# mLSTM decay weights: the stabiliser row goes through DRAM and the causal mask moves to GpSimd

A Trainium2 kernel in Tile, reviewed for correctness before it was run.

## The reference

~~~python
import jax, jax.numpy as jnp
from jax import lax
import numpy as np
D_MODEL = 1024
BATCH = 1
SEQ = 1024
DEPTH = 1
MLA_HEADS = 8
MLA_Q_LORA = 384
MLA_KV_LORA = 256
MLA_NOPE = 64
MLA_ROPE = 32
MLA_V = 64
MLA_W = MLA_HEADS * MLA_V
ROPE_THETA = 10000.0
Q_BLOCK = 128
MLSTM_HEADS = 4
MLSTM_DH = 128
MLSTM_W = MLSTM_HEADS * MLSTM_DH
MLSTM_CHUNK = 64
CONV_WIDTH = 5
D_FF = 4 * D_MODEL
NORM_EPS = 1e-6
IN_SPLITS = (MLA_Q_LORA, MLA_KV_LORA, MLA_ROPE, MLSTM_W, MLSTM_W, MLSTM_W, MLSTM_W, 4 * MLSTM_HEADS, D_MODEL, D_MODEL)
IN_COLS = MLA_Q_LORA + MLA_KV_LORA + MLA_ROPE + 4 * MLSTM_W + 4 * MLSTM_HEADS + 2 * D_MODEL
kernel_name = "hybrid_mla_mlstm_gated_block"
def rmsnorm(x, g):
    xf = x.astype(jnp.float32)
    y = xf * lax.rsqrt(jnp.mean(xf * xf, axis=-1, keepdims=True) + NORM_EPS)
    return (y * g.astype(jnp.float32)).astype(x.dtype)
def split_cols(h):
    outs, off = [], 0
    for w in IN_SPLITS:
        outs.append(h[..., off:off + w])
        off += w
    return outs
def rope_tables(positions):
    inv_freq = ROPE_THETA ** (-jnp.arange(0, MLA_ROPE, 2, dtype=jnp.float32) / MLA_ROPE)
    ang = positions.astype(jnp.float32)[..., None] * inv_freq
    return jnp.cos(ang), jnp.sin(ang)
def apply_rope(x, cos, sin):
    xf = x.astype(jnp.float32)
    half = xf.shape[-1] // 2
    x1, x2 = xf[..., :half], xf[..., half:]
    return jnp.concatenate([x1 * cos - x2 * sin, x2 * cos + x1 * sin], axis=-1).astype(x.dtype)
def mla_attention(q_nope, q_rope, k_nope, k_rope, v):
    B, S, H, _ = q_nope.shape
    nb = S // Q_BLOCK
    scale = (MLA_NOPE + MLA_ROPE) ** -0.5
    qn = q_nope.reshape(B, nb, Q_BLOCK, H, MLA_NOPE).swapaxes(0, 1)
    qr = q_rope.reshape(B, nb, Q_BLOCK, H, MLA_ROPE).swapaxes(0, 1)
    kn = k_nope.astype(jnp.float32)
    kr = k_rope.astype(jnp.float32)
    vf = v.astype(jnp.float32)
    def block(args):
        qn_b, qr_b = args
        s = (jnp.einsum('bqhd,bkhd->bhqk', qn_b.astype(jnp.float32), kn)
             + jnp.einsum('bqhd,bkd->bhqk', qr_b.astype(jnp.float32), kr))
        p = jax.nn.softmax(s * scale, axis=-1)
        return jnp.einsum('bhqk,bkhd->bqhd', p, vf)
    o = lax.map(block, (qn, qr))
    return o.swapaxes(0, 1).reshape(B, S, H * MLA_V).astype(v.dtype)
def mla_branch(c_q, c_kv, k_rope_raw, cos, sin, q_norm_g, w_uq, kv_norm_g, w_ukv):
    B, S, _ = c_q.shape
    q = (rmsnorm(c_q, q_norm_g) @ w_uq).reshape(B, S, MLA_HEADS, MLA_NOPE + MLA_ROPE)
    q_nope = q[..., :MLA_NOPE]
    q_rope = apply_rope(q[..., MLA_NOPE:], cos[:, :, None, :], sin[:, :, None, :])
    k_rope = apply_rope(k_rope_raw, cos, sin)
    kv = (rmsnorm(c_kv, kv_norm_g) @ w_ukv).reshape(B, S, MLA_HEADS, MLA_NOPE + MLA_V)
    k_nope, v = kv[..., :MLA_NOPE], kv[..., MLA_NOPE:]
    return mla_attention(q_nope, q_rope, k_nope, k_rope, v)
def mlstm_chunkwise(q, k, v, i_pre, f_pre):
    B, H, S, DK = q.shape
    DV = v.shape[-1]
    L = MLSTM_CHUNK
    NC = S // L
    qc = q.astype(jnp.float32).reshape(B, H, NC, L, DK)
    kc = k.astype(jnp.float32).reshape(B, H, NC, L, DK) * (DK ** -0.5)
    vc = v.astype(jnp.float32).reshape(B, H, NC, L, DV)
    log_f = jax.nn.log_sigmoid(f_pre.astype(jnp.float32)).reshape(B, H, NC, L)
    log_i = i_pre.astype(jnp.float32).reshape(B, H, NC, L)
    b = jnp.cumsum(log_f, axis=-1)
    b_last = b[..., -1]
    w_end = b_last[..., None] - b + log_i
    def step(carry, inp):
        C, n, m = carry
        k_c, v_c, w_c, bl = inp
        m_new = jnp.maximum(bl + m, jnp.max(w_c, axis=-1))
        decay = jnp.exp(bl + m - m_new)
        w = jnp.exp(w_c - m_new[..., None])
        C_new = decay[..., None, None] * C + jnp.einsum('bhl,bhlk,bhlv->bhkv', w, k_c, v_c)
        n_new = decay[..., None] * n + jnp.einsum('bhl,bhlk->bhk', w, k_c)
        return (C_new, n_new, m_new), (C, n, m)
    init = (jnp.zeros((B, H, DK, DV), jnp.float32), jnp.zeros((B, H, DK), jnp.float32),
            jnp.zeros((B, H), jnp.float32))
    xs = (jnp.moveaxis(kc, 2, 0), jnp.moveaxis(vc, 2, 0), jnp.moveaxis(w_end, 2, 0), jnp.moveaxis(b_last, 2, 0))
    _, (C_prev, n_prev, m_prev) = lax.scan(step, init, xs)
    C_prev = jnp.moveaxis(C_prev, 0, 2)
    n_prev = jnp.moveaxis(n_prev, 0, 2)
    m_prev = jnp.moveaxis(m_prev, 0, 2)
    mask = jnp.tril(jnp.ones((L, L), dtype=bool))
    D = jnp.where(mask, b[..., :, None] - b[..., None, :] + log_i[..., None, :], -jnp.inf)
    inter_log = b + m_prev[..., None]
    m_t = jnp.maximum(inter_log, jnp.max(D, axis=-1))
    inter_w = jnp.exp(inter_log - m_t)
    qk = jnp.einsum('bhctd,bhcsd->bhcts', qc, kc) * jnp.exp(D - m_t[..., None])
    num = inter_w[..., None] * jnp.einsum('bhctk,bhckv->bhctv', qc, C_prev) + jnp.einsum('bhcts,bhcsv->bhctv', qk, vc)
    den = inter_w * jnp.einsum('bhctk,bhck->bhct', qc, n_prev) + jnp.sum(qk, axis=-1)
    h = num / jnp.maximum(jnp.abs(den), jnp.exp(-m_t))[..., None]
    return h.reshape(B, H, S, DV)
def mlstm_branch(mq, mk, mv, mo, mgates, conv_w, conv_b, ig_b, fg_b, out_norm_g):
    B, S, _ = mq.shape
    qk = jnp.concatenate([mq, mk], axis=-1)
    qk = lax.conv_general_dilated(qk, conv_w, window_strides=(1,),
                                  padding=[(CONV_WIDTH // 2, CONV_WIDTH // 2)],
                                  dimension_numbers=('NWC', 'WIO', 'NWC'),
                                  feature_group_count=2 * MLSTM_W) + conv_b
    qk = jax.nn.silu(qk)
    def heads(t):
        return t.reshape(B, S, MLSTM_HEADS, MLSTM_DH).transpose(0, 2, 1, 3)
    q, k, v = heads(qk[..., :MLSTM_W]), heads(qk[..., MLSTM_W:]), heads(mv)
    g = mgates.reshape(B, S, 2, 2, MLSTM_HEADS)
    i_pre = (g[:, :, :, 0, :] + ig_b).transpose(2, 0, 3, 1)
    f_pre = (g[:, :, :, 1, :] + fg_b).transpose(2, 0, 3, 1)
    h_fwd = mlstm_chunkwise(q, k, v, i_pre[0], f_pre[0])
    h_bwd = jnp.flip(mlstm_chunkwise(jnp.flip(q, 2), jnp.flip(k, 2), jnp.flip(v, 2),
                                     jnp.flip(i_pre[1], -1), jnp.flip(f_pre[1], -1)), 2)
    h = h_fwd + h_bwd
    h = h * lax.rsqrt(jnp.mean(h * h, axis=-1, keepdims=True) + NORM_EPS)
    h = h.transpose(0, 2, 1, 3).reshape(B, S, MLSTM_W) * out_norm_g.astype(jnp.float32)
    return (h * jax.nn.sigmoid(mo.astype(jnp.float32))).astype(mq.dtype)
def setup_inputs(seed: int = 0) -> dict:
    key = jax.random.key(seed)
    ks = jax.random.split(key, 24)
    def nrm(k, shape, fan_in):
        return jax.random.normal(k, shape, jnp.float32) * (fan_in ** -0.5)
    def gain(k, shape):
        return 1.0 + 0.02 * jax.random.normal(k, shape, jnp.float32)
    x = jax.random.normal(ks[0], (BATCH, SEQ, D_MODEL), jnp.float32)
    offset = jax.random.randint(ks[1], (BATCH, 1), 0, 1024, dtype=jnp.int32)
    positions = jnp.arange(SEQ, dtype=jnp.int32)[None, :] + offset
    fgate_base = jnp.linspace(3.0, 6.0, MLSTM_HEADS, dtype=jnp.float32)
    return {
        "x": x,
        "positions": positions,
        "norm_mix_g": gain(ks[2], (DEPTH, D_MODEL)),
        "w_in": nrm(ks[3], (DEPTH, D_MODEL, IN_COLS), D_MODEL),
        "mla_q_norm_g": gain(ks[4], (DEPTH, MLA_Q_LORA)),
        "mla_w_uq": nrm(ks[5], (DEPTH, MLA_Q_LORA, MLA_HEADS * (MLA_NOPE + MLA_ROPE)), MLA_Q_LORA),
        "mla_kv_norm_g": gain(ks[6], (DEPTH, MLA_KV_LORA)),
        "mla_w_ukv": nrm(ks[7], (DEPTH, MLA_KV_LORA, MLA_HEADS * (MLA_NOPE + MLA_V)), MLA_KV_LORA),
        "mlstm_conv_w": nrm(ks[8], (DEPTH, CONV_WIDTH, 1, 2 * MLSTM_W), CONV_WIDTH),
        "mlstm_conv_b": 0.02 * jax.random.normal(ks[9], (DEPTH, 2 * MLSTM_W), jnp.float32),
        "mlstm_igate_b": 0.1 * jax.random.normal(ks[10], (DEPTH, 2, MLSTM_HEADS), jnp.float32),
        "mlstm_fgate_b": fgate_base + 0.1 * jax.random.normal(ks[11], (DEPTH, 2, MLSTM_HEADS), jnp.float32),
        "mlstm_out_norm_g": gain(ks[12], (DEPTH, MLSTM_W)),
        "w_branch_mla": nrm(ks[13], (DEPTH, MLA_W, D_MODEL), MLA_W),
        "w_branch_mlstm": nrm(ks[14], (DEPTH, MLSTM_W, D_MODEL), MLSTM_W),
        "w_out": nrm(ks[15], (DEPTH, D_MODEL, D_MODEL), D_MODEL),
        "norm_mlp_g": gain(ks[16], (DEPTH, D_MODEL)),
        "w_mlp_up": nrm(ks[17], (DEPTH, D_MODEL, D_FF), D_MODEL),
        "w_mlp_down": nrm(ks[18], (DEPTH, D_FF, D_MODEL), D_FF),
        "norm_final_g": gain(ks[19], (D_MODEL,)),
    }
def reference(x, positions, norm_mix_g, w_in, mla_q_norm_g, mla_w_uq, mla_kv_norm_g, mla_w_ukv,
              mlstm_conv_w, mlstm_conv_b, mlstm_igate_b, mlstm_fgate_b, mlstm_out_norm_g,
              w_branch_mla, w_branch_mlstm, w_out, norm_mlp_g, w_mlp_up, w_mlp_down, norm_final_g):
    cos, sin = rope_tables(positions)
    for l in range(DEPTH):
        h = rmsnorm(x, norm_mix_g[l])
        c_q, c_kv, k_rope, mq, mk, mv, mo, mgates, gate_a, gate_b = split_cols(h @ w_in[l])
        y_attn = mla_branch(c_q, c_kv, k_rope, cos, sin, mla_q_norm_g[l], mla_w_uq[l],
                            mla_kv_norm_g[l], mla_w_ukv[l])
        y_mlstm = mlstm_branch(mq, mk, mv, mo, mgates, mlstm_conv_w[l], mlstm_conv_b[l],
                               mlstm_igate_b[l], mlstm_fgate_b[l], mlstm_out_norm_g[l])
        merged = (jax.nn.sigmoid(gate_a) * (y_attn @ w_branch_mla[l])
                  + jax.nn.sigmoid(gate_b) * (y_mlstm @ w_branch_mlstm[l]))
        x = x + merged @ w_out[l]
        u = rmsnorm(x, norm_mlp_g[l]) @ w_mlp_up[l]
        x = x + jnp.square(jax.nn.relu(u)) @ w_mlp_down[l]
    return rmsnorm(x, norm_final_g)
_drawn_inputs = setup_inputs
def setup_inputs(seed=0):
    import zlib
    import numpy as np
    out = dict(_drawn_inputs(seed))
    spreads = {}
    factors = {'norm_mix_g': 5.039,
     'mla_q_norm_g': 8.0,
     'mla_kv_norm_g': 8.0,
     'mlstm_conv_b': 64.0,
     'mlstm_igate_b': 64.0,
     'mlstm_out_norm_g': 37.321,
     'norm_mlp_g': 8.96,
     'norm_final_g': 8.171}
    for name, (base, spread) in spreads.items():
        noise = np.random.default_rng([zlib.crc32(name.encode()), seed]).standard_normal(out[name].shape)
        drawn = base * np.exp(spread * noise) if base else spread * noise
        out[name] = __import__('jax').numpy.asarray(drawn.astype(out[name].dtype))
    for name, factor in factors.items():
        out[name] = (out[name] * factor).astype(out[name].dtype)
    return out
~~~

## The kernel before

This version passed the check below.

Parts that the change does not touch are left out, as marked.

~~~python
import math
from contextlib import ExitStack
import numpy as np
import concourse.bass as bass
import concourse.tile as tile
from concourse import mybir
from concourse.masks import make_identity
from concourse._compat import with_exitstack
F32 = mybir.dt.float32
F32R = mybir.dt.float32r
I32 = mybir.dt.int32
AF = mybir.ActivationFunctionType
ALU = mybir.AluOpType
AX = mybir.AxisListType
PSUM = bass.MemoryType.PSUM
P = 128
S = 1024
D = 1024
NT = S // P
KT = D // P
EPS = 1e-6
QL, KVL, ROPE, NOPE, VD = 384, 256, 32, 64, 64
MH = 8
LH, DH = 4, 128
DFF = 4096
IN_COLS = 4784
OFF_CQ, OFF_CKV, OFF_MQ, OFF_MK, OFF_MV, OFF_MO, OFF_MG, OFF_GA, OFF_GB = (
    0, 384, 672, 1184, 1696, 2208, 2720, 2736, 3760)
SCALE = (NOPE + ROPE) ** -0.5
CSC = 0.25 * DH ** -0.5
NEG = -1.0e30
VW = DH + 2
@with_exitstack
def kernel_body(ctx: ExitStack, tc: tile.TileContext, x, positions, norm_mix_g, w_in, mla_q_norm_g,
# ... lines 35 to 39 left out
    const = ctx.enter_context(tc.tile_pool(name="const", bufs=1))
    sm = ctx.enter_context(tc.tile_pool(name="small", bufs=4))
    sl = ctx.enter_context(tc.tile_pool(name="slots", bufs=NSLOT))
    wp = ctx.enter_context(tc.tile_pool(name="wp", bufs=NWR))
    dr = ctx.enter_context(tc.tile_pool(name="dr", bufs=16, space=bass.MemoryType.DRAM))
    psa = ctx.enter_context(tc.tile_pool(name="psa", bufs=2, space=PSUM))
    psb = ctx.enter_context(tc.tile_pool(name="psb", bufs=4, space=PSUM))
    ctx.enter_context(nc.allow_non_contiguous_dma(reason="weight column blocks"))
    cnt = [0]
    def nm(p):
        cnt[0] += 1
        return f"{p}{cnt[0]}"
    def slot(shape, dt=F32, p="s"):
        return sl.tile(shape, dt, tag="s", name=nm(p))
    def small(shape, dt=F32, tag="m", bufs=4):
        return sm.tile(shape, dt, tag=tag, name=nm("m"), bufs=bufs)
    def bankA(p="a"):
        return psa.tile([P, 1024], F32, tag="A", name=nm(p))
    def bankB(p="b"):
        return psb.tile([P, 512], F32, tag="B", name=nm(p))
    def dump(name, ap, dst):
        if name in dbg:
            nc.sync.dma_start(out=dst(dbg[name]), in_=ap)
    def split(h, l, src, scale=None, eng=None):
        if scale is None:
            nc.scalar.copy(out=h, in_=src)
# ... lines 66 to 70 left out
    class Stream:
# ... lines 72 to 75 left out
        def add(self, key, w, cols, K):
            N = sum(n for _, n in cols)
# ... lines 78 to 82 left out
        def load(self, upto):
            for i in range(self.pos + len(self.raw), min(len(self.plan), upto)):
                ky, segs, kn, N = self.plan[i]
                raw = wp.tile([P, kn, N], F32, tag="wr", name=nm("wr"))
# ... lines 87 to 137 left out
    class Tr:
# ... lines 139 to 150 left out
        def whole(self, half, k):
            return self.h[half][k // 2][:, k % 2, :], self.l[half][k // 2][:, k % 2, :]
        def tile(self, t, k):
            c = slice((t % 4) * P, (t % 4 + 1) * P)
            h, l = self.whole(t // 4, k)
            return h[:, c], l[:, c]
    def nat_mm(ps, tr, t, wts, extra=()):
        n = len(wts)
        for k in range(n):
            xh, xl = tr.tile(t, k)
# ... lines 161 to 188 left out
    HD = NOPE + ROPE
    GROUPS = ((0, 1, 2), (3, 4, 5), (6, 7))
# ... lines 191 to 212 left out
    NF = DFF // P
    xt = [slot([P, 1024], F32, "x") for _ in range(8)]
    def load_x(*ts):
        for t in ts:
            nc.sync.dma_start(out=xt[t], in_=x[0, t * P:(t + 1) * P, :])
    boot = slot([P, 1024], F32, "boot")
    nc.scalar.dma_start(out=boot[0:8, 0:P], in_=norm_mix_g[0].rearrange("(k p) -> k p", p=P))
    load_x(0, 1)
    nc.scalar.dma_start(out=boot[0:8, P:2 * P].bitcast(I32), in_=positions[0].rearrange("(c p) -> c p", p=P))
    w_ml.load(1)
    load_x(2, 3)
    w_ml.load(3)
    load_x(4, 5, 6, 7)
    stage = boot[0:80, 0:P]
    pos_i, pos_f = boot[0:8, P:2 * P].bitcast(I32), boot[0:8, 2 * P:3 * P]
    tri = [boot[:, (3 + d) * P:(4 + d) * P] for d in range(2)]
    gates = boot[:, 5 * P:6 * P].rearrange("p (i d c h) -> p i d c h", i=2, d=2, c=8)
    rr = boot[:, 6 * P:6 * P + 64]
    ident = boot[:, 7 * P:8 * P]
    make_identity(nc, ident)
    identr = const.tile([P, P], F32R, name="identr")
    nc.vector.tensor_copy(out=identr, in_=ident)
    ident = identr.bitcast(F32)
    ones_c = const.tile([P, 1], F32, name="ones_c")
    nc.vector.memset(ones_c, 1.0)
    negm = []
    for d in range(2):
        t = tri[d]
        nc.gpsimd.memset(t, 1.0)
        sgn = 1 if d == 0 else -1
        nc.gpsimd.affine_select(out=t, in_=t, pattern=[[sgn, P]], compare_op=ALU.is_ge, fill=0.0, base=0,
                                channel_multiplier=-sgn)
        r = const.tile([P, P], F32R, name=f"neg{d}")
        nc.vector.tensor_scalar(out=r, in0=t, scalar1=-NEG, scalar2=NEG, op0=ALU.mult, op1=ALU.add)
        negm.append(r)
    mhalf = const.tile([P, 4], F32, name="mhalf")
    nc.gpsimd.memset(mhalf, -0.5)
    def rstd(mean, n):
        t = small([P, 4], tag="rs0")
        nc.gpsimd.tensor_scalar(out=t[:, :n], in0=mean, scalar1=EPS, scalar2=1.0, op0=ALU.add, op1=ALU.mult)
        r = small([P, 4], tag="rs1")
        nc.gpsimd.tensor_tensor(out=r[:, :n], in0=t[:, :n], in1=mhalf[:, :n], op=ALU.pow)
        return r
    vec_rows = [("gmix", norm_mix_g, 8), ("gq", mla_q_norm_g, 3), ("gkv", mla_kv_norm_g, 2),
                ("cb", mlstm_conv_b, 8), ("go", mlstm_out_norm_g, 4), ("gmlp", norm_mlp_g, 8)]
    vo, r0 = {}, 0
    for n, ap, k in vec_rows:
        vo[n] = r0
        r0 += k
    vo["cw"] = r0
    r0 += 40
    bias_bc = const.tile([P, 2, 2, 4], F32, name="bias_bc")
    pv = bankB()
    nc.tensor.transpose(out=pv[:, 0:8], in_=stage[0:8], identity=ident[0:8, 0:8])
    vmix = const.tile([P, 8], F32, name="vmix")
    nc.vector.tensor_copy(out=vmix, in_=pv[:, 0:8])
    vecs = const.tile([P, 80], F32, name="vecs")
    def load_vecs():
        for n, ap, k in vec_rows[1:]:
            nc.sync.dma_start(out=stage[vo[n]:vo[n] + k, :], in_=ap[0].rearrange("(k p) -> k p", p=P))
        nc.sync.dma_start(out=stage[vo["cw"]:r0, :], in_=mlstm_conv_w[0, :, 0, :].rearrange("j (m p) -> (j m) p", p=P))
        nc.sync.dma_start(out=bias_bc[:, 0], in_=mlstm_igate_b.broadcast_to([P, 2, 4]))
        nc.sync.dma_start(out=bias_bc[:, 1], in_=mlstm_fgate_b.broadcast_to([P, 2, 4]))
    def late_vecs():
        pv = bankB()
        nc.tensor.transpose(out=pv[:, 0:r0], in_=stage[0:r0], identity=ident[0:r0, 0:r0])
        nc.vector.tensor_copy(out=vecs[:, 0:r0], in_=pv[:, 0:r0])
        nc.vector.tensor_scalar(out=vecs[:, vo["go"]:vo["go"] + 4], in0=vecs[:, vo["go"]:vo["go"] + 4], scalar1=0.5,
# ... lines 281 to 284 left out
    def norm_x(t):
        ms = small([P, 4], tag="ms")
        jk = slot([P, 1024], F32, "j")
        nc.scalar.activation(out=jk, in_=xt[t], func=AF.Square, scale=1.0 / 32.0, accum_out=ms[:, 0:1])
        r = rstd(ms[:, 0:1], 1)
        if t == 0:
            nc.vector.tensor_scalar(out=xt[t], in0=xt[t], scalar1=r[:, 0:1], scalar2=None, op0=ALU.mult)
        else:
            nc.gpsimd.tensor_scalar(out=xt[t], in0=xt[t], scalar1=r[:, 0:1], scalar2=1.0, op0=ALU.mult, op1=ALU.mult)
    def transpose_x(q):
        half, c = q // 2, slice((q % 2) * 256, (q % 2) * 256 + 256)
        for k2 in range(4):
            if q % 2 == 0:
                xT.alloc(half, k2)
            pb = bankB()
            for i in range(2):
                for j in range(2):
                    nc.tensor.transpose(out=pb[:, (i * 2 + j) * P:(i * 2 + j + 1) * P],
                                        in_=xt[q * 2 + j][:, (k2 * 2 + i) * P:(k2 * 2 + i + 1) * P], identity=ident)
            for i in range(2):
                h, l = xT.whole(half, k2 * 2 + i)
# ... lines 306 to 318 left out
    posT = const.tile([P, 8], F32, name="posT")
    def positions_in():
        nc.gpsimd.tensor_copy(out=pos_f, in_=pos_i)
        pp = bankB()
        nc.tensor.transpose(out=pp[:, 0:8], in_=pos_f, identity=ident[0:8, 0:8])
        nc.vector.tensor_copy(out=posT, in_=pp[:, 0:8])
    rot = {}
    def rotary():
# ... lines 327 to 331 left out
        for i in range(16):
            nc.gpsimd.memset(invt[:, i:i + 1], float(invf[i]))
        ang = ang_s[:, 0:256].rearrange("p (w t i) -> p w t i", w=2, t=8)
        cyc = slot([P, 2, 8, 16])
        for w in range(2):
            nc.vector.tensor_tensor(out=ang[:, w], in0=posT.unsqueeze(2).broadcast_to([P, 8, 16]),
                                    in1=invt.unsqueeze(1).broadcast_to([P, 8, 16]), op=ALU.mult)
            nc.vector.tensor_scalar(out=cyc[:, w], in0=ang[:, w], scalar1=float(np.float32(1 / (2 * math.pi))),
                                    scalar2=0.25 if w == 0 else 0.0, op0=ALU.mult, op1=ALU.add)
        nc.vector.tensor_scalar(out=cyc, in0=cyc, scalar1=12582912.0, scalar2=None, op0=ALU.add)
        nc.vector.tensor_scalar(out=cyc, in0=cyc, scalar1=12582912.0, scalar2=None, op0=ALU.subtract)
# ... lines 343 to 345 left out
        for cc in (c1, c2, c3):
            nc.vector.scalar_tensor_tensor(out=ang, in0=cyc, scalar=-cc, in1=ang, op0=ALU.mult, op1=ALU.add)
        nc.vector.tensor_scalar(out=ang[:, 0], in0=ang[:, 0], scalar1=math.pi / 2, scalar2=None, op0=ALU.add)
        nc.vector.tensor_scalar(out=ang, in0=ang, scalar1=-3.1415925, scalar2=3.1415925, op0=ALU.max, op1=ALU.min)
        nc.scalar.activation(out=cs, in_=ang, func=AF.Sin)
        dump("cs", cs, lambda o: o)
        cos2, sin2 = [tab[:, w * 256:(w + 1) * 256].rearrange("p (t a i) -> p t a i", t=8, a=2) for w in range(2)]
        nc.vector.tensor_copy(out=cos2, in_=cs[:, 0].unsqueeze(2).broadcast_to([P, 8, 2, 16]))
        nc.vector.tensor_scalar(out=sin2[:, :, 0, :], in0=cs[:, 1], scalar1=-1.0, scalar2=None, op0=ALU.mult)
        nc.vector.tensor_copy(out=sin2[:, :, 1, :], in_=cs[:, 1])
        rot.update(cos=cos2, sin=sin2, k=tab[:, 512:768].rearrange("p (t d) -> p t d", t=8))
    G = {}
    def gt(n, shape=(P, 64), dt=F32):
        return const.tile(list(shape), dt, name="g_" + n)
    def gs(gtmp):
# ... lines 361 to 368 left out
        return take
    def v4(ap):
        return ap.rearrange("p (d c h) -> p d c h", d=2, c=8)
    def gate_chain():
# ... lines 373 to 379 left out
        z, z2, pl = tk(), tk(), tk()
        nc.scalar.activation(out=z, in_=na, func=AF.Tanh, scale=-0.5)
        nc.vector.tensor_scalar(out=z2, in0=z, scalar1=3.0, scalar2=None, op0=ALU.add)
        nc.vector.reciprocal(out=z2, in_=z2)
# ... lines 384 to 392 left out
        nc.vector.scalar_tensor_tensor(out=lf, in0=pl, scalar=-2.0, in1=mf, op0=ALU.mult, op1=ALU.add)
        p1 = bankB()
        for d in range(2):
            nc.tensor.matmul(out=p1[:, d * 32:(d + 1) * 32], lhsT=tri[d], rhs=lf[:, d * 32:(d + 1) * 32],
                             start=True, stop=True)
        b = tk()
        nc.vector.tensor_copy(out=b, in_=p1[:, 0:64])
        g = gt("g")
        nc.vector.tensor_tensor(out=g, in0=gi, in1=b, op=ALU.subtract)
        p2 = bankB()
        nc.tensor.transpose(out=p2[0:64, 0:P], in_=g, identity=ident)
        gT = tk((64, P))
        nc.vector.tensor_copy(out=gT, in_=p2[0:64, 0:P])
# ... lines 406 to 409 left out
        nc.vector.tensor_tensor_scan(out=cm[32:64, ::-1], data0=rv, data1=rv, initial=-3.0e38, op0=ALU.max,
                                     op1=ALU.max)
        gm = gt("gm", (64, 1))
        nc.vector.tensor_reduce(out=gm, in_=gT, axis=AX.X, op=ALU.max)
        p3 = bankB()
        nc.tensor.matmul(out=p3[:, 0:64], lhsT=gm.broadcast_to([64, P]), rhs=ident[0:64, 0:64], start=True, stop=True)
        nc.tensor.matmul(out=p3[:, 64:128], lhsT=ones_c.broadcast_to([P, P]), rhs=lf, start=True, stop=True)
        nc.tensor.transpose(out=p3[:, 128:192], in_=cm, identity=ident[0:64, 0:64])
        gb = tk2((P, 3, 64))
        nc.vector.tensor_copy(out=gb, in_=p3[:, 0:192].rearrange("p (a b) -> p a b", a=3))
        gmx, bl, cmn = gb[:, 0], gb[:, 1], gb[:, 2]
        mp, mx = tk2(), tk2()
        mp4, gm4, bl4 = v4(mp), v4(gmx), v4(bl)
        nc.vector.memset(mp, 0.0)
        for d in range(2):
            for i in range(7):
                c, n = (i, i + 1) if d == 0 else (7 - i, 6 - i)
                nc.vector.tensor_tensor(out=mp4[:, d, n], in0=mp4[:, d, c], in1=gm4[:, d, c], op=ALU.max)
                nc.vector.tensor_tensor(out=mp4[:, d, n], in0=mp4[:, d, n], in1=bl4[:, d, c], op=ALU.add)
        nc.vector.tensor_tensor(out=mx, in0=mp, in1=gmx, op=ALU.max)
        m2 = tk2()
        nc.vector.tensor_tensor(out=m2, in0=mp, in1=cmn, op=ALU.max)
        ea = tk2((P, 4, 64))
        nc.vector.tensor_tensor(out=ea[:, 0], in0=mp, in1=mx, op=ALU.subtract)
        nc.vector.tensor_tensor(out=ea[:, 1], in0=g, in1=mx, op=ALU.subtract)
        nc.vector.tensor_tensor(out=ea[:, 2], in0=mp, in1=m2, op=ALU.subtract)
        nc.vector.scalar_tensor_tensor(out=ea[:, 3], in0=b, scalar=-1.0, in1=m2, op0=ALU.mult, op1=ALU.subtract)
        ex = gt("ex", (P, 4, 64))
        nc.scalar.activation(out=ex, in_=ea, func=AF.Exp)
        nc.vector.tensor_scalar(out=ex[:, 1], in0=ex[:, 1], scalar1=CSC, scalar2=None, op0=ALU.mult)
        rhl = slot([P, 8, 40])
        nc.vector.memset(rhl, 0.0)
        m2v = m2.rearrange("p (d c h) -> p c d h", d=2, c=8)
        nc.scalar.activation(out=rr.bitcast(F32R), in_=m2, func=AF.Copy, scale=-1.0)
        rv4 = rr.rearrange("p (d c h) -> p c d h", d=2, c=8)
        o4 = rhl.rearrange("p c (a r) -> p c a r", a=5)
        for d in range(2):
            nc.vector.tensor_copy(out=rhl[:, :, d * 4:d * 4 + 4], in_=rv4[:, :, d])
            nc.vector.scalar_tensor_tensor(out=rhl[:, :, 32 + d * 4:36 + d * 4], in0=m2v[:, :, d], scalar=-1.0,
                                           in1=rv4[:, :, d], op0=ALU.mult, op1=ALU.subtract)
        rT = slot([P, 1024], F32R, "rT")
        for q in range(2):
            p4 = bankB()
            for c in range(4):
                nc.tensor.transpose(out=p4[0:40, c * P:(c + 1) * P], in_=rhl[:, q * 4 + c, :], identity=ident)
            nc.scalar.copy(out=rT[0:40, q * 512:(q + 1) * 512], in_=p4[0:40, :])
        sel = gt("sel", (40, 8), F32R)
        nc.vector.tensor_tensor(out=sel, in0=ident[0:40, 0:8], in1=ident[0:40, 32:40], op=ALU.add)
        G.update(g=v4(g), dec=v4(ex[:, 0]), w=v4(ex[:, 1]), iw=v4(ex[:, 2]), enm=v4(ex[:, 3]), rT=rT, sel=sel)
        for n in ("lf", "b", "g", "mp", "m2"):
            dump("g_" + n, {"lf": lf, "b": b, "g": g, "mp": mp, "m2": m2}[n], lambda o: o)
    inp = {}
    def mlstm_in(h):
        v, th, qk = {}, {}, []
        def vo():
            wt = w_ml.get(("vo", h))
            N = 2 * DH + (16 if h == 0 else 0)
            v[0] = slot([P, 8, DH], F32, "v")
            th[0] = slot([P, 8, DH], F32, "mo")
            per = 2 if h == 0 else 4
            for t0 in range(0, 8, per):
                pa = bankA()
                pv_ = pa.rearrange("p (t n) -> p t n", t=per)
                for j in range(per):
                    t = t0 + j
                    if h == 0 and t in (1, 3):
                        transpose_x((t + 3) // 2)
                        if t == 3:
                            late_vecs()
                    nat_mm(pv_[:, j, 0:N], xT, t0 + j, wt)
                    yield 2.6
                if h == 0:
                    for j in range(per):
                        nc.vector.tensor_tensor(
                            out=gates[:, :, :, t0 + j, :],
                            in0=pv_[:, j, 256:272].rearrange("p (d i h) -> p i d h", d=2, i=2),
                            in1=bias_bc, op=ALU.add)
                nc.scalar.copy(out=v[0][:, t0:t0 + per, :], in_=pv_[:, :, 0:DH])
                nc.scalar.activation(out=th[0][:, t0:t0 + per, :], in_=pv_[:, :, DH:2 * DH], func=AF.Tanh, scale=0.5)
            nc.gpsimd.tensor_scalar(out=th[0], in0=th[0], scalar1=1.0, scalar2=1.0, op0=ALU.add, op1=ALU.mult)
            if h == 0:
                gate_chain()
            else:
                sums_on()
        def conv():
            for i in range(2):
# ... lines 496 to 499 left out
                raw = slot([P, 1024], F32, "raw")
                nc.scalar.copy(out=raw, in_=pa)
                acc = slot([P, 1024], F32, "acc")
                nc.vector.tensor_scalar(out=acc, in0=raw, scalar1=vec("cw", 2 * 8 + m), scalar2=vec("cb", m),
                                        op0=ALU.mult, op1=ALU.add)
                for j in (0, 1, 3, 4):
                    o = j - 2
                    a, b = max(0, -o), min(S, S - o)
                    nc.vector.scalar_tensor_tensor(out=acc[:, a:b], in0=raw[:, a + o:b + o],
                                                   scalar=vec("cw", j * 8 + m), in1=acc[:, a:b], op0=ALU.mult,
                                                   op1=ALU.add)
                def silu(raw=raw, acc=acc):
                    nc.scalar.activation(out=raw, in_=acc, func=AF.Tanh, scale=0.5)
                    nc.vector.scalar_tensor_tensor(out=acc, in0=raw, scalar=1.0, in1=acc, op0=ALU.add, op1=ALU.mult)
                    defer(DCONV[1], parts)
                def parts(acc=acc):
                    hh = slot([P, 1024], F32R, "qh")
                    ll = slot([P, 1024], F32R, "ql")
                    split(hh, ll, acc)
                    qk.append((acc, hh, ll))
                defer(DCONV[0], silu)
        yield from seq(vo(), conv()) if h == 0 else seq(conv(), vo())
        v, th = v[0], th[0]
        inp[h] = (v, th, qk)
    def mlstm_core(h):
        settle()
        v, th, ((_, qh, ql), (k2, kh, kl)) = inp.pop(h)
        def weights(q):
            cs_ = slice(q * 512, (q + 1) * 512)
            ew = slot([P, 2, 512], F32, "ew")
            for d in range(2):
                pe = bankB()
                p = d * 4 + h
                nc.tensor.matmul(out=pe, lhsT=G["sel"][:, p:p + 1].broadcast_to([40, P]), rhs=G["rT"][0:40, cs_],
                                 start=True, stop=False)
                nc.tensor.matmul(out=pe.rearrange("p (c t) -> p c t", c=4), lhsT=identr,
                                 rhs=negm[d].unsqueeze(1).broadcast_to([P, 4, P]), start=False, stop=True)
                for c in range(4):
                    nc.scalar.activation(out=ew[:, d, c * P:(c + 1) * P], in_=pe[:, c * P:(c + 1) * P], func=AF.Exp,
                                         bias=G["g"][:, d, q * 4 + c, h:h + 1])
                yield 0.43
            ps = bankB()
            for c in range(4):
                t = slice((q * 4 + c) * P, (q * 4 + c + 1) * P)
                o = ps[:, c * P:(c + 1) * P]
                nc.tensor.matmul(out=o, lhsT=kh[:, t], rhs=qh[:, t], start=True, stop=False)
                nc.tensor.matmul(out=o, lhsT=kh[:, t], rhs=ql[:, t], start=False, stop=False)
                nc.tensor.matmul(out=o, lhsT=kl[:, t], rhs=qh[:, t], start=False, stop=True)
            yield 1.3
            wts = []
            for d in range(2):
                nc.vector.scalar_tensor_tensor(out=ew[:, d], in0=ps, scalar=CSC, in1=ew[:, d], op0=ALU.mult,
                                               op1=ALU.mult)
            for d in range(2):
                wt = slot([P, 2, 512], F32R, "wt")
                split(wt[:, 0], wt[:, 1], ew[:, d])
                wts.append(wt)
            return wts
        W = [None, None]
        W[0] = yield from weights(0)
        knh = slot([P, 8, DH], F32R, "knh")
        knl = slot([P, 8, DH], F32R, "knl")
        for q in range(2):
            pb = bankB()
            for c in range(4):
                cc = q * 4 + c
                nc.tensor.transpose(out=pb[:, c * P:(c + 1) * P], in_=k2[:, cc * P:(cc + 1) * P], identity=ident)
            split(knh[:, q * 4:(q + 1) * 4, :].rearrange("p c d -> p (c d)"),
                  knl[:, q * 4:(q + 1) * 4, :].rearrange("p c d -> p (c d)"), pb)
# ... lines 569 to 571 left out
        split(vh[:, :, 0:DH], vl[:, :, 0:DH], v)
        nc.gpsimd.memset(vh[:, :, DH:DH + 1].bitcast(F32), 1.0)
        nc.gpsimd.memset(vh[:, :, DH + 1:VW].bitcast(F32), 0.0)
        nc.gpsimd.memset(vl[:, :, DH:VW].bitcast(F32), 0.0)
        cst = [slot([P, 4, 2, VW], F32, "cst") for _ in range(2)]
        def st(c, d):
            return cst[c // 4][:, c % 4, d, :]
        nc.gpsimd.memset(st(0, 0), 0.0)
        nc.gpsimd.memset(st(7, 1), 0.0)
        for q in range(2):
            vw = slot([P, 4, 2, VW], F32, "vw")
            for d in range(2):
                wv = G["w"][:, d, q * 4:(q + 1) * 4, h:h + 1]
                nc.gpsimd.tensor_tensor(out=vw[:, :, d, 0:DH], in0=v[:, q * 4:(q + 1) * 4, :],
                                        in1=wv.broadcast_to([P, 4, DH]), op=ALU.mult)
                nc.gpsimd.tensor_copy(out=vw[:, :, d, DH:DH + 1], in_=wv)
            nc.gpsimd.memset(vw[:, :, :, DH + 1:VW], 0.0)
            a = slot([P, 4, 2, VW], F32R, "vwh")
            b = slot([P, 4, 2, VW], F32R, "vwl")
            split(a, b, vw)
            for c in range(q * 4, q * 4 + 4):
                pb = bankB()
                o = pb[:, 0:2 * VW]
                ac = a[:, c % 4].rearrange("p d n -> p (d n)")
# ... lines 596 to 599 left out
                if c < 7:
                    nc.vector.scalar_tensor_tensor(out=st(c + 1, 0), in0=st(c, 0), scalar=G["dec"][:, 0, c, h:h + 1],
                                                   in1=pb[:, 0:VW], op0=ALU.mult, op1=ALU.add)
                if c > 0:
                    nc.scalar.copy(out=st(c - 1, 1), in_=pb[:, VW:2 * VW])
                yield 0.33
        for c in range(7, 0, -1):
            nc.vector.scalar_tensor_tensor(out=st(c - 1, 1), in0=st(c, 1), scalar=G["dec"][:, 1, c, h:h + 1],
                                           in1=st(c - 1, 1), op0=ALU.mult, op1=ALU.add)
        ch, cl = [], []
        for q in range(2):
            a = slot([P, 4, 2, VW], F32R, "ch")
            b = slot([P, 4, 2, VW], F32R, "cl")
            split(a, b, cst[q])
            ch.append(a)
            cl.append(b)
        W[1] = yield from weights(1)
        y = slot([P, 8, DH], F32, "y")
        def normalise(q, nd):
            den = small([P, 4, 2, 1], tag="den", bufs=2)
            nc.vector.scalar_tensor_tensor(out=den[:, :, :, 0], in0=nd[:, :, :, DH], scalar=-1.0,
                                           in1=nd[:, :, :, DH], op0=ALU.mult, op1=ALU.max)
            nc.vector.tensor_tensor(out=den[:, :, :, 0], in0=den[:, :, :, 0],
                                    in1=G["enm"][:, :, q * 4:(q + 1) * 4, h].rearrange("p d c -> p c d"),
                                    op=ALU.max)
            nc.vector.reciprocal(out=den, in_=den)
            for c in range(4):
                cc = q * 4 + c
                nc.vector.tensor_scalar(out=y[:, cc, :], in0=nd[:, c, 0, 0:DH], scalar1=den[:, c, 0, :], scalar2=None,
                                        op0=ALU.mult)
                nc.vector.scalar_tensor_tensor(out=y[:, cc, :], in0=nd[:, c, 1, 0:DH], scalar=den[:, c, 1, :],
                                               in1=y[:, cc, :], op0=ALU.mult, op1=ALU.add)
            defer(DY[1], lambda: squares(q, nd))
        def squares(q, nd):
# ... lines 634 to 686 left out
    class Pair:
        def __init__(self, w, c0):
            self.w, self.c0, self.ops = w, c0, {}
        def load(self, n=2):
            self.raw = []
            for j in range(n):
                raw = wp.tile([P, 8, P], F32, tag="wr", name=nm("wr"))
# ... lines 694 to 782 left out
    wd_d = [dr.tile([P, 4, 512], F32, tag="wdd", name=nm("wdd"), bufs=DFF // P // 2) for _ in range(DFF // P // 2)]
# ... lines 784 to 800 left out
    def sigmoid(s, to, name):
        nc.vector.tensor_scalar(out=s, in0=s, scalar1=0.5, scalar2=0.5, op0=ALU.mult, op1=ALU.add)
        dt_ = dr.tile([P, 1024], F32, tag=name, name=nm(name), bufs=8)
# ... lines 804 to 814 left out
    def branch(m):
# ... lines 816 to 820 left out
        dt_ = dr.tile([P, 1024], F32, tag="brb", name=nm("db"), bufs=8)
        nc.sync.dma_start(out=dt_, in_=s)
        brb.append(dt_)
    GA = 6
    gpairs = ([Pair(wi, OFF_GA + m * P) for m in range(GA, 8, 2)] + [Pair(wi, OFF_GB + m * P) for m in range(0, 8, 2)])
    BX = {}
# ... lines 827 to 851 left out
    def gate_pair(i):
        pr, nx = gpairs[i], gpairs[i + 1] if i + 1 < len(gpairs) else None
        if i + 2 < len(gpairs):
            gpairs[i + 2].load()
        second = i >= (8 - GA) // 2
        br = []
        for m in range(2 * i - 8 + GA, 2 * i - 6 + GA) if second else ():
            br.append(slot([P, 1024], F32, "br"))
            nc.sync.dma_start(out=br[-1], in_=brb[m])
        rows = seven(pr, BX, nx, lambda j, r: nc.scalar.activation(out=r, in_=r, func=AF.Tanh, scale=0.5), gearly.pop(i, None),
                     i + 1 >= GEARLY)
        for j in range(2):
            r = rows[j].rearrange("p a n -> p (a n)")
            if not second:
                sigmoid(r, siga, "siga")
                continue
            nc.vector.scalar_tensor_tensor(out=r, in0=r, scalar=1.0, in1=br[j], op0=ALU.add, op1=ALU.mult)
            dt_ = dr.tile([P, 1024], F32, tag="brg", name=nm("brg"), bufs=8)
            nc.sync.dma_start(out=dt_, in_=r)
            brg.append(dt_)
        if i == 0:
            sums_on()
# ... lines 874 to 876 left out
    def rope(dst, src, t, hn, eng):
        s4 = src.rearrange("p h (a i) -> p h a i", a=2)
        d4 = dst.rearrange("p h (a i) -> p h a i", a=2)
        tmp = small([P, 3, 2, 16], tag="rp", bufs=2)[:, 0:hn]
        sin, cos = (rot[n][:, t].unsqueeze(1).broadcast_to([P, hn, 2, 16]) for n in ("sin", "cos"))
        eng.tensor_tensor(out=tmp, in0=s4[:, :, ::-1, :], in1=sin, op=ALU.mult)
        eng.tensor_tensor(out=d4, in0=s4, in1=cos, op=ALU.mult)
        eng.tensor_tensor(out=d4, in0=d4, in1=tmp, op=ALU.add)
    def latents():
        def flip(tr, kn, g, half, cn):
            for k in range(kn):
                if k % 2 == 0:
                    tr.alloc(half, k // 2)
                pb = bankB()
                for j in range(4):
                    nc.tensor.transpose(out=pb[:, j * P:(j + 1) * P], in_=cn[j // 2][:, j % 2, k * P:(k + 1) * P],
                                        identity=ident)
                h_, l_ = tr.whole(half, k)
                split(h_, l_, pb, vec(g, k))
                yield 0.45
        later = None
        for tr, kn, key, N, g, nrm in ((cq, 3, "cq", QL, "gq", QL), (ckv, 2, "ckv", KVL + ROPE, "gkv", KVL)):
# ... lines 899 to 901 left out
            for half in range(2):
                cn = []
                ms = small([P, 4], tag="ms")
                for j2 in range(2):
                    cc = slot([P, 2, 512], F32, "c")
                    for j in range(2):
                        t = half * 4 + j2 * 2 + j
                        pj = bankB()[:, 0:N]
                        nat_mm(pj, xT, t, wt)
                        yield N * 24 / 2400
                        m = ms[:, j2 * 2 + j:j2 * 2 + j + 1]
                        nc.scalar.activation(out=cc[:, j, 0:nrm], in_=pj[:, 0:nrm], func=AF.Square, scale=nrm ** -0.5,
                                             accum_out=m)
                        if N > nrm:
                            nc.scalar.copy(out=cc[:, j, nrm:N], in_=pj[:, nrm:N])
                        r = rstd(m, 1)
                        nc.vector.tensor_scalar(out=cc[:, j, 0:nrm], in0=pj[:, 0:nrm], scalar1=r[:, 0:1], scalar2=None,
                                                op0=ALU.mult)
                        if N > nrm:
                            rope(rot["k"][:, t:t + 1, :], cc[:, j, nrm:N].unsqueeze(1), t, 1, nc.gpsimd)
                    cn.append(cc)
                    if half == 1 or j2 == 1:
                        sums_on()
                    if later is not None and j2 == 0:
                        yield from flip(*later)
                        later = None
                later = (tr, kn, g, half, cn)
        up["last flip"] = flip(*later)
    TIN, TCORE, TMM = 42.0, 14.5, 10.4
    w_ga.fetch(1)
    weave((mlstm_in(0), TIN))
    positions_in()
    weave((gate_a((0,)), TMM))
    for h in range(LH - 1):
        weave((urgent(mlstm_core(h), HPC), TCORE), (seq(gate_a((h,) if h else ()), mlstm_in(h + 1)), TIN + (TMM if h else 0)))
    BX.update({f"{f + 1}{t + 1}": [(xT.h[t][2 * f + q], xT.l[t][2 * f + q]) for q in range(2)]
               for f in range(2) for t in range(2)})
    GEARLY = 2
    gearly = {}
    def soon():
        for i in range(GEARLY):
            gpairs[i].load(1)
            gpairs[i].plain()
            gearly[i] = yield from first_products(gpairs[i], BX)
    weave((urgent(mlstm_core(3), HPC), TCORE), (seq(flip_y(0, 1, 2), gate_a(range(3, GA))), (GA - 3) * TMM + 2.7))
    weave((soon(), 1.0))
    weave((flip_y(3), 1.0))
    w_br.fetch(2)
    prep = seq(x_sums(0), x_sums(1))
    g0 = gpairs[0]
    for m in range(8):
        weave((branch(m), 1.0))
        next(prep)
# ... lines 955 to 966 left out
    def up_flip(half, qs, QK):
        for i in range(len(QK)):
            for w in range(2):
                pb = bankB()
                for j in range(4):
                    nc.tensor.transpose(out=pb[0:HD, j * P:(j + 1) * P], in_=qs[j][:, w, i, :], identity=ident)
                tt = slot([P, 2, 512], F32R, "qkT")
                split(tt[0:HD, 0], tt[0:HD, 1], pb[0:HD, :], SCALE if w == 0 else None)
                QK[i][w].append(tt)
                yield 0.45
    def up_first(heads):
        hn, h0 = len(heads), heads[0]
        wq, wkv = w_at.get(("uq", h0)), w_at.get(("ukv", h0))
        per = 1024 // (hn * P)
        per = 4 if per >= 4 else 2
        VV = [slot([P, per, hn, 2, VD], F32R, "vv") for _ in range(8 // per)]
        QK = [[[], []] for _ in heads]
        for half in range(2):
            qs = []
            for j in range(4):
# ... lines 987 to 992 left out
                qk_ = slot([P, 2, hn, HD], F32, "qk")
                nc.scalar.copy(out=qk_[:, 0], in_=pq)
                nc.scalar.copy(out=qk_[:, 1, :, 0:NOPE], in_=pk[:, :, 0:NOPE])
                rope(qk_[:, 0, :, NOPE:HD], qk_[:, 0, :, NOPE:HD], t, hn, nc.gpsimd)
                nc.gpsimd.tensor_copy(out=qk_[:, 1, :, NOPE:HD],
                                      in_=rot["k"][:, t:t + 1, :].broadcast_to([P, hn, ROPE]))
                vt = VV[t // per][:, t % per]
                split(vt[:, :, 0, :], vt[:, :, 1, :], pk[:, :, NOPE:P])
                qs.append(qk_)
                yield 2.1
                if h0 == 0 and t == 1:
                    yield from up.pop("last flip")
            if half == 0:
                if h0 == 0:
                    q0 = qs
                else:
                    yield from up_flip(0, qs, QK)
            elif h0 == 0:
# ... lines 1011 to 1018 left out
    def scores(hd, q):
        Q, K, _ = qkv[hd]
# ... lines 1021 to 1052 left out
    def apply_v(step):
        hd, q, k2 = step
        VV = qkv[hd][2]
# ... lines 1056 to 1070 left out
    LAG, FLAG = 2, 4
# ... lines 1072 to 1137 left out
    NP = DFF // P // 2
    pairs = [Pair(w_mlp_up[0], 2 * P * p) for p in range(NP)]
    EARLY = 5
    B = {}
    hid_d = [dr.tile([P, 7, 512], F32, tag="hid", name=nm("hid"), bufs=NP) for _ in range(NP)]
    xmd = [dr.tile([P, 1024], F32, tag="xmd", name=nm("xmd"), bufs=8) for _ in range(8)]
# ... lines 1144 to 1167 left out
    msq = const.tile([P, 8], F32, name="msq")
    rsq = const.tile([P, 8], F32, name="rsq")
# ... lines 1170 to 1245 left out
    GD = 4
    def raw_pair(srcs):
        r = wp.tile([P, 2, 512], F32, tag="wr", name=nm("wr"))
# ... lines 1249 to 1295 left out
    def finish_first(t):
        ms = const.tile([P, 4], F32, name="msl")
# ... lines 1298 to 1327 left out
    NG = NP // GD
# ... lines 1329 to 1331 left out
    for g in range(NG):
# ... lines 1333 to 1341 left out
        A = [bankA(), bankA()]
# ... lines 1343 to 1373 left out
        A = [bankA(), bankA()]
# ... lines 1375 to 1411 left out
NSLOT, NWR, HP, HPM, HPC, DCONV, DY = 46, 4, 30, 60, 0, (7.0, 3.0), (0.5, 2.0, 2.5)
_INS = ["x", "positions", "norm_mix_g", "w_in", "mla_q_norm_g", "mla_w_uq", "mla_kv_norm_g", "mla_w_ukv",
        "mlstm_conv_w", "mlstm_conv_b", "mlstm_igate_b", "mlstm_fgate_b", "mlstm_out_norm_g", "w_branch_mla",
        "w_branch_mlstm", "w_out", "norm_mlp_g", "w_mlp_up", "w_mlp_down", "norm_final_g"]
def kernel(**inputs):
# ... lines 1417 to 1420 left out
    for name in _INS:
        a = np.ascontiguousarray(inputs[name])
        arrays[f"in_{name}"] = a
        args.append(nc.dram_tensor(f"in_{name}", a.shape, mybir.dt.from_np(a.dtype), kind="ExternalInput").ap())
    args.append(nc.dram_tensor("out_0", (1, S, D), F32, kind="ExternalOutput").ap())
# ... lines 1426 to 1430 left out
~~~

## The change

The decay matrix of each mLSTM head no longer needs TensorE or a PSUM bank. The negated stabiliser `-m2` is transposed once to eight rows, stored in a DRAM tile, and each head loads its two rows broadcast over all partitions. ScalarE then takes `exp(rb + g)` straight from SBUF, and GpSimd `affine_select` zeroes the non-causal triangle. This drops the F32R high/low split, the `sel` and `negm` constants and four pairs of matmuls per head, so `TCORE` is lowered.

~~~diff
--- before.py
+++ after.py
@@ -234,18 +234,14 @@
     nc.vector.tensor_copy(out=identr, in_=ident)
     ident = identr.bitcast(F32)
     ones_c = const.tile([P, 1], F32, name="ones_c")
     nc.vector.memset(ones_c, 1.0)
-    negm = []
     for d in range(2):
         t = tri[d]
         nc.gpsimd.memset(t, 1.0)
         sgn = 1 if d == 0 else -1
         nc.gpsimd.affine_select(out=t, in_=t, pattern=[[sgn, P]], compare_op=ALU.is_ge, fill=0.0, base=0,
                                 channel_multiplier=-sgn)
-        r = const.tile([P, P], F32R, name=f"neg{d}")
-        nc.vector.tensor_scalar(out=r, in0=t, scalar1=-NEG, scalar2=NEG, op0=ALU.mult, op1=ALU.add)
-        negm.append(r)
     mhalf = const.tile([P, 4], F32, name="mhalf")
     nc.gpsimd.memset(mhalf, -0.5)
     def rstd(mean, n):
         t = small([P, 4], tag="rs0")
@@ -436,27 +432,22 @@
         nc.vector.scalar_tensor_tensor(out=ea[:, 3], in0=b, scalar=-1.0, in1=m2, op0=ALU.mult, op1=ALU.subtract)
         ex = gt("ex", (P, 4, 64))
         nc.scalar.activation(out=ex, in_=ea, func=AF.Exp)
         nc.vector.tensor_scalar(out=ex[:, 1], in0=ex[:, 1], scalar1=CSC, scalar2=None, op0=ALU.mult)
-        rhl = slot([P, 8, 40])
-        nc.vector.memset(rhl, 0.0)
         m2v = m2.rearrange("p (d c h) -> p c d h", d=2, c=8)
-        nc.scalar.activation(out=rr.bitcast(F32R), in_=m2, func=AF.Copy, scale=-1.0)
-        rv4 = rr.rearrange("p (d c h) -> p c d h", d=2, c=8)
-        o4 = rhl.rearrange("p c (a r) -> p c a r", a=5)
+        mr = slot([P, 8, 2, 4], F32, "mr")
         for d in range(2):
-            nc.vector.tensor_copy(out=rhl[:, :, d * 4:d * 4 + 4], in_=rv4[:, :, d])
-            nc.vector.scalar_tensor_tensor(out=rhl[:, :, 32 + d * 4:36 + d * 4], in0=m2v[:, :, d], scalar=-1.0,
-                                           in1=rv4[:, :, d], op0=ALU.mult, op1=ALU.subtract)
-        rT = slot([P, 1024], F32R, "rT")
+            nc.vector.tensor_scalar(out=mr[:, :, d, :], in0=m2v[:, :, d, :], scalar1=-1.0, scalar2=None, op0=ALU.mult)
+        rT = slot([P, 1024], F32, "rT")
         for q in range(2):
             p4 = bankB()
             for c in range(4):
-                nc.tensor.transpose(out=p4[0:40, c * P:(c + 1) * P], in_=rhl[:, q * 4 + c, :], identity=ident)
-            nc.scalar.copy(out=rT[0:40, q * 512:(q + 1) * 512], in_=p4[0:40, :])
-        sel = gt("sel", (40, 8), F32R)
-        nc.vector.tensor_tensor(out=sel, in0=ident[0:40, 0:8], in1=ident[0:40, 32:40], op=ALU.add)
-        G.update(g=v4(g), dec=v4(ex[:, 0]), w=v4(ex[:, 1]), iw=v4(ex[:, 2]), enm=v4(ex[:, 3]), rT=rT, sel=sel)
+                nc.tensor.transpose(out=p4[0:8, c * P:(c + 1) * P],
+                                    in_=mr[:, q * 4 + c].rearrange("p d h -> p (d h)"), identity=ident)
+            nc.scalar.copy(out=rT[0:8, q * 512:(q + 1) * 512], in_=p4[0:8, :])
+        rows = dr.tile([8, 1024], F32, tag="rows", name=nm("rows"), bufs=1)
+        nc.sync.dma_start(out=rows, in_=rT[0:8, :])
+        G.update(g=v4(g), dec=v4(ex[:, 0]), w=v4(ex[:, 1]), iw=v4(ex[:, 2]), enm=v4(ex[:, 3]), rows=rows)
         for n in ("lf", "b", "g", "mp", "m2"):
             dump("g_" + n, {"lf": lf, "b": b, "g": g, "mp": mp, "m2": m2}[n], lambda o: o)
     inp = {}
     def mlstm_in(h):
@@ -523,22 +514,24 @@
         inp[h] = (v, th, qk)
     def mlstm_core(h):
         settle()
         v, th, ((_, qh, ql), (k2, kh, kl)) = inp.pop(h)
+        rb = []
+        for d in range(2):
+            rb.append(slot([P, 1024], F32, "rb"))
+            nc.sync.dma_start(out=rb[d], in_=G["rows"][d * 4 + h:d * 4 + h + 1, :].broadcast_to([P, 1024]))
         def weights(q):
             cs_ = slice(q * 512, (q + 1) * 512)
             ew = slot([P, 2, 512], F32, "ew")
             for d in range(2):
-                pe = bankB()
-                p = d * 4 + h
-                nc.tensor.matmul(out=pe, lhsT=G["sel"][:, p:p + 1].broadcast_to([40, P]), rhs=G["rT"][0:40, cs_],
-                                 start=True, stop=False)
-                nc.tensor.matmul(out=pe.rearrange("p (c t) -> p c t", c=4), lhsT=identr,
-                                 rhs=negm[d].unsqueeze(1).broadcast_to([P, 4, P]), start=False, stop=True)
                 for c in range(4):
-                    nc.scalar.activation(out=ew[:, d, c * P:(c + 1) * P], in_=pe[:, c * P:(c + 1) * P], func=AF.Exp,
-                                         bias=G["g"][:, d, q * 4 + c, h:h + 1])
-                yield 0.43
+                    cc = q * 4 + c
+                    nc.scalar.activation(out=ew[:, d, c * P:(c + 1) * P], in_=rb[d][:, cc * P:(cc + 1) * P],
+                                         func=AF.Exp, bias=G["g"][:, d, cc, h:h + 1])
+                sgn = 1 if d == 0 else -1
+                e4 = ew[:, d].rearrange("p (c t) -> p c t", c=4)
+                nc.gpsimd.affine_select(out=e4, in_=e4, pattern=[[0, 4], [sgn, P]], compare_op=ALU.is_ge, fill=0.0,
+                                        base=0, channel_multiplier=-sgn)
             ps = bankB()
             for c in range(4):
                 t = slice((q * 4 + c) * P, (q * 4 + c + 1) * P)
                 o = ps[:, c * P:(c + 1) * P]
@@ -926,9 +919,9 @@
                         yield from flip(*later)
                         later = None
                 later = (tr, kn, g, half, cn)
         up["last flip"] = flip(*later)
-    TIN, TCORE, TMM = 42.0, 14.5, 10.4
+    TIN, TCORE, TMM = 42.0, 13.6, 10.4
     w_ga.fetch(1)
     weave((mlstm_in(0), TIN))
     positions_in()
     weave((gate_a((0,)), TMM))
~~~

## The check

The check is the build for the chip, then a run in the instruction-level simulator with its race detector on. The run must end, and the outputs must be finite and agree with the reference within bounds. The ways it can end:

A. it passes
B. a data race: two accesses to the same memory (SBUF, PSUM or DRAM) that nothing orders, a PSUM bank conflict among them
C. a semaphore race: a wait that different increments can meet, or an increment or clear that is not ordered with a wait and can change what the wait sees
D. deadlock or hang: instructions wait on each other for ever, whether the build finds the cycle, the simulator stops, or the run times out
E. NaN or inf turns up in an output or on the way
F. wrong values: finite, but they differ from the reference by more than the check allows
G. a read of memory that was never written or still holds another tile's data, or an access out of bounds
H. the build refuses the kernel: no space, an operand or instruction that the hardware rules do not allow, or a check of the builder such as low-precision accumulation
I. the chip stops the program with an error

## The review, before the run

**Order of mask and exponential (highest risk).** The old code added `negm` (`NEG = -1.0e30`) in PSUM, so `AF.Exp` saw a very negative argument wherever the mask applied. The new code runs `func=AF.Exp, bias=G["g"][:, d, cc, h:h + 1]` on the full 128×128 block and masks afterwards.

In the kept triangle, `m2 = max(mp, cmn)` bounds `g[s]`, so the argument is at most 0. In the discarded triangle (s > t for d = 0) nothing bounds `g[s] - m2[t]`.

Size for head 0:
- `norm_mix_g` is scaled by 5.039, so the gate pre-activations have standard deviation near 5. The forget bias is about 3.
- The mean of `-log_sigmoid(f)` is then about 0.95 per step. The kernel's chunk is 128 rows, so `b` ends near -122, with a spread of about 21 between chunks.
- `g = gi - b` therefore climbs by about 120 across a chunk.
- `m2` at the chunk's first row is `max(mp, g[0])`. `mp` carries the previous chunk's maximum plus `bl`, so it returns to the scale of the input gate. In chunk 0 it is 0.
- The argument at s = 127, t = 0 is therefore roughly 110 to 125.

fp32 exp overflows above 88.7. Head 0 has 16 chunk/direction pairs and most of them cross that line. Head 1 (bias 4, `b` near -90) crosses it sometimes. The input-gate bias largely cancels. Inf in `ew` is close to certain.

**What happens to the inf.** `affine_select` with `fill=0.0` selects rather than multiplies, so `ew` should be finite before `ps * CSC * ew`, and the final output could still be correct. The ScalarE instruction itself has written inf, and a simulator that requires finite results on the way stops there. Elsewhere the kernel avoids this: `initial=-3.0e38`, `NEG` finite, and every other gate exponent is bounded. `ea[:, 3]` is at most `-i`, which is tens at most.

**Mask geometry.** `pattern=[[0, 4], [sgn, P]]` with `channel_multiplier=-sgn` keeps t ≥ s for d = 0 and s ≥ t for d = 1. This is the same rule as `tri`, repeated over four chunks. It runs in place on SBUF, as the `tri` build does. Safe.

**Row layout.** `mr` is `[P, c, d, h]`; the transpose of `mr[:, q*4+c]` gives row `d*4+h`. The reader takes `G["rows"][d * 4 + h:d * 4 + h + 1, :]`, column `cc*P+t`. These agree. The whole of `rT[0:8]` is written before its DMA, so there is no uninitialised read.

**Ordering.** The store to `rows`, the broadcast loads, four activations, `affine_select` and the vector product all go through Tile tiles, so dependencies are tracked. `rows` is allocated once with `bufs=1` and never rewritten. A step-0 source on a DRAM load is legal and already used for `bias_bc`. No semaphores are written by hand.

**PSUM.** The `pe` banks disappear and `ps` is unchanged. `p4` uses rows 0 to 7 of one bank per q. GpSimd touches only SBUF. Safe.

**Slots.** One long-lived `rT` is replaced by two `rb` tiles per core, held until `weights(1)`. That is one more live slot through the middle of a core. A rough count there is 16 for `xT`, about 19 for the core, 6 to 9 for the next head's inputs, plus the earlier `y` tiles: around 44 to 46 of 46. A build-time slot deadlock is possible but not shown by the visible lines.

**Numerics of the kept part.** `-m2` is now plain fp32 instead of an F32R pair, and the bias is applied in fp32. This is not worse than before.

**Removed names.** `negm`, `sel` and `G["rT"]` have no remaining use in the visible code. Losing two yields only shifts the weave.

The place that deserves the least trust is the unmasked `AF.Exp` in `weights`.

A 0.23, B 0.01, C 0.01, D 0.07, E 0.60, F 0.03, G 0.01, H 0.03, I 0.01

Forecast: E

## The result

The version produced NaN or inf.

~~~text
NonfiniteError: dt.float32@rb151_932_set:[[1024, 128], [1, 128]]_acted has 1331 nonfinite elements, 8.123779296875%
~~~

## The repair

A later version passed the same check. Against the failing version:

~~~diff
--- before.py
+++ after.py
@@ -513,30 +513,30 @@
         v, th = v[0], th[0]
         inp[h] = (v, th, qk)
     def mlstm_core(h):
         settle()
         v, th, ((_, qh, ql), (k2, kh, kl)) = inp.pop(h)
         rb = []
         for d in range(2):
             rb.append(slot([P, 1024], F32, "rb"))
             nc.sync.dma_start(out=rb[d], in_=G["rows"][d * 4 + h:d * 4 + h + 1, :].broadcast_to([P, 1024]))
+            sgn = 1 if d == 0 else -1
+            r3 = rb[d].rearrange("p (c t) -> p c t", c=8)
+            nc.gpsimd.affine_select(out=r3, in_=r3, pattern=[[0, 8], [sgn, P]], compare_op=ALU.is_ge, fill=NEG,
+                                    base=0, channel_multiplier=-sgn)
         def weights(q):
             cs_ = slice(q * 512, (q + 1) * 512)
             ew = slot([P, 2, 512], F32, "ew")
             for d in range(2):
                 for c in range(4):
                     cc = q * 4 + c
                     nc.scalar.activation(out=ew[:, d, c * P:(c + 1) * P], in_=rb[d][:, cc * P:(cc + 1) * P],
                                          func=AF.Exp, bias=G["g"][:, d, cc, h:h + 1])
-                sgn = 1 if d == 0 else -1
-                e4 = ew[:, d].rearrange("p (c t) -> p c t", c=4)
-                nc.gpsimd.affine_select(out=e4, in_=e4, pattern=[[0, 4], [sgn, P]], compare_op=ALU.is_ge, fill=0.0,
-                                        base=0, channel_multiplier=-sgn)
             ps = bankB()
             for c in range(4):
                 t = slice((q * 4 + c) * P, (q * 4 + c + 1) * P)
                 o = ps[:, c * P:(c + 1) * P]
                 nc.tensor.matmul(out=o, lhsT=kh[:, t], rhs=qh[:, t], start=True, stop=False)
                 nc.tensor.matmul(out=o, lhsT=kh[:, t], rhs=ql[:, t], start=False, stop=False)
                 nc.tensor.matmul(out=o, lhsT=kl[:, t], rhs=qh[:, t], start=False, stop=True)
             yield 1.3
             wts = []
~~~

## Which parts matter

Each of these was run through the same check:

- only the part of the repair at lines 522 to 522 (from `def weights(q):`) of the failing version: passed the check
- only the part of the repair at lines 530 to 533 (from `sgn = 1 if d == 0 else -1`) of the failing version: produced NaN or inf, as before

## Why

The fault is that the mask is applied after the exponential. In the failing version `weights` first runs ScalarE over whole 128×128 blocks: `in_=rb[d][:, cc * P:(cc + 1) * P]` with `func=AF.Exp, bias=G["g"][:, d, cc, h:h + 1]`. Only then does GpSimd run `affine_select` on `ew` with `fill=0.0`. The exponential is therefore also taken over the non-causal triangle, which the reference, in its own chunks of 64, sets to minus infinity first.

At partition s and column t the argument is `g[s] - m2[t]`. On the kept side `m2` comes from `max(mp, cmn)`, where `cmn` is the running maximum of `g`, so the argument is at most 0. On the discarded side nothing bounds it.

`g = gi - b`, and `b` is a cumulative sum of log forget gates over 128 rows, so `g` grows along the chunk in scan order. The gains in `norm_mix_g` give gate pre-activations a spread near 5. With a forget bias near 3, that costs about 0.95 per step, so `g` climbs by about 120 over the chunk. An fp32 exponential overflows above about 88.7.

The tool's message fits. The printed pattern `[[1024, 128], [1, 128]]` is one 128×128 block of a 1024-wide `rb` tile, and `_acted` marks the activation's result. 1331 of 16384 elements is the printed 8.12 per cent.

The discarded triangle has 8128 elements. A corner triangle of side 51 has 1326, which is what a steady climb of about 1.15 per step would give if `m2[t]` followed `g[t]`. That estimate agrees in scale with the 0.95 above; it is not a proof of which elements overflowed.

The version before the change added `negm`, with `NEG = -1.0e30`, to the logits in PSUM before `AF.Exp`, so the masked side gave 0.

The repair puts `affine_select` on `rb[d]` with `fill=NEG`, straight after the load and before `def weights(q):`. The masked argument becomes about -1.0e30 and its exponential is 0, while kept elements are unchanged. Its pattern, `[[0, 8], [sgn, P]]`, is the same mask repeated over eight chunks instead of four.

The runs of parts decide. The inserted lines alone pass, with the later `fill=0.0` select still in place. Removing that later select alone still produces NaN or inf. The insertion is thus the whole cure, and the removal only drops a mask that has become redundant. It is a real cure and not a silencing, because the out-of-range argument no longer exists.

The evidence does not settle which chunk the message names, since the pattern does not give it. It also does not settle whether the later `affine_select` would have discarded the inf and left a correct output. The check stopped at the activation.

## On a chip

Harm on a chip is not shown: if `affine_select` writes its fill without doing arithmetic on the old value, the overflowed elements would become 0 before the vector product reads them, and only the finiteness check would object. The Trainium skill's page "ScalarE: Activation LUTs" says that `exp` overflows far on the positive side, but nothing shown says what GpSimd does with such an element.

## The review in hindsight

The review was right. It put the order of mask and exponential first and compared it with the old `negm` added before `AF.Exp`. It then asked what bounds the argument on the discarded side: "nothing bounds `g[s] - m2[t]`".

Putting numbers on the climb of `g` (0.95 per step over 128 rows, against 88.7) turned a suspicion into a forecast. It also separated the inf written by ScalarE from the final output and said that the check stops at the former. The message, which names an activation result built from `rb`, bears that out.

Its claim that most of the 16 chunk and direction pairs of head 0 overflow remains an estimate. The one reported block neither confirms nor refutes it.

## What to carry to other kernels

When a change moves a mask from before an exponential to after it, bound the argument over the masked region too, with the real spread of the inputs and the full chunk length. A stabiliser taken as a maximum over kept elements bounds only those. Filling the logits with a large finite negative number before the exponential made the masked exponentials 0 here; the kept arguments still need a bound of their own. Filling the result with 0 afterwards does not change the exponential already taken, and the simulator's check looks at intermediates.
